# A change to a kernel

A Trainium2 kernel in raw Bass. Each change is traced through the code before it is run; then its result is given, and at the end why.

## The inputs

From the reference program:

~~~python
D_MODEL = 1024
BATCH = 1
SEQ = 256
DEPTH = 2
NORM_EPS = 1e-6
CONV_WIDTH = 4
DN_HEADS = 4
DN_HEAD_DIM = 128
DN_WIDTH = DN_HEADS * DN_HEAD_DIM
DN_CHUNK = 64
MB_HEADS = 4
MB_HEAD_DIM = 128
MB_WIDTH = MB_HEADS * MB_HEAD_DIM
MB_BLOCK = 256
MB_TOP_K = 3
MB_QUERY_BLOCK = 16
MB_SCALE = MB_HEAD_DIM ** -0.5
ROPE_THETA = 500000.0
ROPE_DIMS = MB_HEAD_DIM // 4
LRU_WIDTH = 512
LRU_GROUPS = 8
LRU_GROUP_DIM = LRU_WIDTH // LRU_GROUPS
LRU_C = 8.0
N_BRANCH = 3
FFN_HIDDEN = -(-8 * D_MODEL // (3 * 256)) * 256
IN_SPLIT_WIDTHS = (DN_WIDTH, DN_WIDTH, DN_WIDTH, DN_WIDTH, DN_HEADS, DN_HEADS,
                   MB_WIDTH, MB_WIDTH, MB_WIDTH, LRU_WIDTH, LRU_WIDTH, N_BRANCH * D_MODEL)
IN_COLS = sum(IN_SPLIT_WIDTHS)
kernel_name = 'hybrid_deltanet_moba_rglru_block'
~~~

The reference program's inputs, by name, type and shape:

~~~text
x: float32 [1, 256, 1024]
norm_mix: float32 [2, 1024]
w_in: float32 [2, 1024, 7688]
b_gate: float32 [2, 3072]
dn_conv: float32 [2, 4, 1536]
dn_a_log: float32 [2, 4]
dn_dt_bias: float32 [2, 4]
dn_norm: float32 [2, 128]
dn_out: float32 [2, 512, 1024]
mb_out: float32 [2, 512, 1024]
lru_conv_w: float32 [2, 4, 512]
lru_conv_b: float32 [2, 512]
lru_w_r: float32 [2, 8, 64, 64]
lru_b_r: float32 [2, 512]
lru_w_i: float32 [2, 8, 64, 64]
lru_b_i: float32 [2, 512]
lru_lambda: float32 [2, 512]
lru_out: float32 [2, 512, 1024]
w_o: float32 [2, 1024, 1024]
norm_ffn: float32 [2, 1024]
ffn_in: float32 [2, 1024, 5632]
ffn_down: float32 [2, 2816, 1024]
norm_final: float32 [1024]
~~~

## The kernel

This version passes the check below. Parts that the changes do not touch are left out, as marked.

~~~python
from contextlib import ExitStack
import numpy as np
import concourse.bass as bass
from concourse import mybir
F32 = mybir.dt.float32
F32R = mybir.dt.float32r
I32 = mybir.dt.int32
ALU = mybir.AluOpType
ACT = mybir.ActivationFunctionType
AX = mybir.AxisListType.X
P = 128
D = 1024
T = 256
L = 2
HEADS = 4
HD = 128
CHUNK = 64
NCH = T // CHUNK
TAPS = 4
EPS = 1e-6
FFN = 2816
KT = D // P
HALF = 1024
C_IN = 30
C_Y = 6
C_WO = 4
PAIRS = FFN // 256
C_FFN = 3 * PAIRS
CH = C_IN + C_Y + C_WO + C_FFN
NH = 2 * CH
FFN0 = C_IN + C_Y + C_WO
RING = 5
AHEAD = RING - 1
TQ, TK, TV, TMQ, TMK, TMV, TLX, TLY, TZ, TG = 0, 4, 8, 12, 16, 20, 24, 28, 32, 36
NT = 60
OFF = {}
def _place(names):
    at = 0
    for name, n in names:
        OFF[name] = at
        at += n
    return at
NPAR = _place([("wab", KT * 8), ("conv", 16 * TAPS), ("convb", 4), ("br", 4), ("bi", 4), ("lam", 4),
               ("dnorm", 1), ("bg", 24), ("alog", 4), ("dtb", 4), ("wr", 512), ("wi", 512)])
CON = {}
# ... lines 46 to 51 left out
NCON = _at
class Signal:
    def __init__(self, sem, name, known):
        self.sem, self.name = sem, name
        self.base, self.per, self.marks = known.get(name, (0, 0, {}))
        self.n, self.new, self.start = 0, {}, 0
        self.layer = None
    def up(self, step=None):
        self.n += 1
        if step is not None:
            self.new[step] = self.n
        return self.sem, 1
    def open_layer(self):
        self.start, self.n = self.n, 0
        self.pre, self.new = self.new, {}
    def at(self, l, step, prev=False):
        n = self.base + self.marks.get(step, 1)
        if prev:
            return self.sem, l * self.per + (n - self.per)
        return self.sem, l * self.per + n
    def last(self, l, back=0):
        return self.sem, (l * self.per + self.base if l is not None else 0) + self.n - back
    def learnt(self):
        return (self.start, self.n, self.new)
def build(nc, wstream, params, consts, norms, x_in, out, known):
    ctx = ExitStack()
    with ctx:
        def sb(name, shape, dt=F32):
            return ctx.enter_context(nc.sbuf_tensor(name, shape, dt))
        def sem(name):
            return ctx.enter_context(nc.semaphore(name))
# ... lines 83 to 88 left out
        proj = sb("proj", [P, NT, T])
# ... lines 90 to 94 left out
        rstd = sb("rstd", [P, T])
        tmp = sb("tmp", [P, 2, 2 * T])
        tmq = sb("tmq", [P, 2 * T])
        Tm = sb("Tm", [P, 8, CHUNK])
        Rm = sb("Rm", [P, 8, CHUNK])
        attnT = sb("attnT", [P, 8, CHUNK])
        Vb = sb("Vb", [P, 8, HD])
        Kend = sb("Kend", [P, 8, HD])
# ... lines 103 to 105 left out
        bank = [ctx.enter_context(nc.psum_tensor(f"bank{i}", [P, 512], F32)) for i in range(8)]
# ... lines 107 to 110 left out
        PE = Signal(sem("tensor_done"), "pe", known)
        DV = Signal(sem("vector_done"), "dv", known)
        AC = Signal(sem("scalar_done"), "ac", known)
        signals = (PE, DV, AC)
        block = ctx.enter_context(nc.Block())
        def c_(name, n=None, p=slice(0, P)):
            return con[p, CON[name]:CON[name] + n]
        def p_(name, i=0, n=1, p=slice(0, P)):
            return par[p, OFF[name] + i:OFF[name] + i + n]
        sm = {}
        at = 0
# ... lines 122 to 128 left out
        def tiles(t, n, p=slice(0, P)):
            return proj[p, t:t + n, :]
        def flat(ap):
            return ap.rearrange("p a b -> p (a b)")
        def mat(t):
            return flat(tiles(t, 2)).rearrange("p (g c) -> p g c", g=8)
        def over(ap, n):
            return ap.unsqueeze(1).broadcast_to([ap.shape[0], n, ap.shape[1]])
        def each(ap, n):
            return ap.unsqueeze(2).broadcast_to([ap.shape[0], ap.shape[1], n])
        SQ, EG, E1, E2, LM, LT = 48, 44, 36, 38, 40, 42
        CM, XM = 8, 10
        PR, PT, VTOK = 48, 54, 44
        S0, WB, VN = 8, 16, 18
        XC, TR, TI, A0, UU, HS = 12, 52, 48, 24, 20, 52
        MIX = 0
        lower, upper = slice(0, 64), slice(64, 128)
        halves = ((0, lower), (1, upper))
        def Sst(i):
            return flat(tiles(S0 + 2 * i, 2)).rearrange("p (h e) -> p h e", h=HEADS)
        Wb = flat(tiles(WB, 2)).rearrange("p (h e) -> p h e", h=HEADS)
        vnb = flat(tiles(VN, 2)).rearrange("p (h e) -> p h e", h=HEADS)
        def b3(i, g):
            return bank[i][:, :].rearrange("p (g c) -> p g c", g=g)
        def ffn_of(c):
            i = c - FFN0
            if i < 2:
                return ("gate", "up")[i], 0
            if i == C_FFN - 1:
                return "down", PAIRS - 1
            j, r = divmod(i - 2, 3)
            return (("gate", j + 1), ("up", j + 1), ("down", j))[r]
        CONV_AT = (3, 5, 7, 9, 11, 15)
        uses = (NH - 1) // RING
        assert NH - 1 == uses * RING
        LAST = NH - 1
        XRAW, XSPLIT = 56, 4
        def raw_of(m):
            return flat(tiles(XRAW, 4)) if m == LAST else raw[:, m % RING, :]
        def whi_of(m):
            return flat(bhi[:, XSPLIT:XSPLIT + 4, :]) if m == LAST else whi[:, m % RING, :]
        def wlo_of(m):
            return flat(blo[:, XSPLIT:XSPLIT + 4, :]) if m == LAST else wlo[:, m % RING, :]
        def landed(l, m, nxt=False):
            if m == LAST:
                return loaded_last, 16 * (l + 1)
            return loaded_raw[m % RING], 16 * (l * uses + m // RING + 1 + (uses if nxt else 0))
        def last_user(m):
            return LAST - RING + m
        @block.sync
        def _(sp):
            def load(g, m):
                sp.dma_start(raw_of(m), wstream[g, :, (m % 2) * HALF:(m % 2 + 1) * HALF]).then_inc(
                    loaded_last if m == LAST else loaded_raw[m % RING], 16)
# ... lines 183 to 208 left out
        def _(pe):
            def products(dst, wcol, m, hi, lo, first, last):
                pe.matmul(dst, whi_of(m)[:, wcol], hi, start=first, stop=False, skip_group_check=True)
                pe.matmul(dst, whi_of(m)[:, wcol], lo, start=False, stop=False, skip_group_check=True)
                return pe.matmul(dst, wlo_of(m)[:, wcol], hi, start=False, stop=last, skip_group_check=True)
            def wait_split(l, k):
                if k < AHEAD:
                    pe.wait_ge(*DV.at(l, ("lo_next", k), prev=True))
                else:
                    pe.wait_ge(*DV.at(l, ("lo", k)))
            def cols(j):
                return slice(j * P, (j + 1) * P)
            def by_output(l, k, dst, start_kt, act_wait=None):
                for i in range(4):
                    kt = start_kt + i
                    if act_wait is not None:
                        act_wait(kt)
                    if i == 3:
                        early_waits(l, k)
                    for n in range(2):
                        ins = products(dst[:, n * T:(n + 1) * T], cols(2 * i + n), k,
                                       ahi[:, kt, :], alo[:, kt, :], kt == 0 and n == 0, kt == KT - 1)
                ins.then_inc(*PE.up(("bulk", k)))
            def y_half(k, base):
                c = k // 2 - C_IN
                br = c % 3
                for i in range(2):
                    kt = (k % 2) * 2 + i
                    for n in range(4):
                        ins = products(bank[base + n // 2][:, (n % 2) * T:(n % 2 + 1) * T], cols(4 * i + n), k,
                                       bhi[:, 4 * br + kt, :], blo[:, 4 * br + kt, :],
                                       kt == 0 and n % 2 == 0, kt == 3)
                ins.then_inc(*PE.up(("bulk", k)))
            def by_contraction(k, hi, lo, first, last):
                for n in range(8):
                    ins = products(bank[4 + n // 2][:, (n % 2) * T:(n % 2 + 1) * T], cols(n), k, hi, lo,
                                   first and n % 2 == 0, last)
                    if last and n % 2:
                        ins.then_inc(*PE.up(("acc", k, n // 2)))
                if not last:
                    ins.then_inc(*PE.up(("bulk", k)))
                else:
                    PE.new[("bulk", k)] = PE.n
            def early_waits(l, k):
                if k == 18:
                    pe.wait_ge(*DV.at(l, "knorm"))
                if k == 20:
                    pe.wait_ge(*DV.at(l, "lmat"))
                if 24 <= k <= 33:
                    i, part = divmod(k - 24, 2)
                    pe.wait_ge(*DV.at(l, ("xcopy", i) if part else ("level", i)))
                if 34 < k <= 45 and (k - 34) % 3 == 1:
                    pe.wait_ge(*DV.at(l, ("w", (k - 34) // 3)))
            def exact(dst, lhsT, rhs, start=True, stop=True):
                return pe.matmul(dst, lhsT, rhs, start=start, stop=stop, skip_group_check=True)
            def norm_sum(l, step):
                pe.wait_ge(*DV.at(l, (step, "acc")))
                for m in range(2):
                    for i in range(2):
                        ins = exact(bank[2][:, m:m + 1], tmq[:, i * T + m * P:i * T + (m + 1) * P], c_("ones", 1), i == 0, i == 1)
                ins.then_inc(*PE.up((step, "sum")))
            def spread(dst, col, m):
                return exact(dst[:, m * P:(m + 1) * P], col.broadcast_to([P, P]), c_("ident", P))
            def norm_spread(l, step):
                pe.wait_ge(*DV.at(l, (step, "nr")))
                for m in range(2):
                    ins = spread(bank[2], sm["nr"][:, m:m + 1], m)
                ins.then_inc(*PE.up((step, "spread")))
            def side(l, k):
                if k == 1:
                    pe.wait_ge(loaded_con, 16)
                    norm_sum(l, "mix")
                    pe.wait_ge(*DV.at(l, "wab"))
# ... lines 282 to 286 left out
                        ins = pe.matmul(dst, wabl[:, w], ahi[:, kt, :], start=False, stop=kt == KT - 1, skip_group_check=True)
                    ins.then_inc(*PE.up("ab"))
                    norm_spread(l, "mix")
                if k == 2:
                    norm_spread(l, "mix")
                if k == 3:
                    pe.wait_ge(*DV.at(l, "abrows"))
                    for m in range(2):
                        ins = exact(bank[3][:, T + 8 * m:T + 8 * m + 8], proj[0:8, EG, m * P:(m + 1) * P], c_("ident", 8, slice(0, 8)))
# ... lines 296 to 362 left out
                        ins.then_inc(*PE.up(("TX", i)))
                if k == 26:
                    pe.wait_ge(*DV.at(l, "rope"))
                    pe.wait_ge(*DV.at(l, "vb"))
                    for h in range(HEADS):
                        exact(b3(5, 4)[:, h, :], proj[:, TMQ + h, 0:P], proj[:, TMK + h, 0:P])
                        ins = exact(bank[3 + h // 2][:, (h % 2) * T:(h % 2 + 1) * T], proj[:, TMQ + h, P:T], proj[:, TMK + h, :])
# ... lines 370 to 444 left out
            with pe.Fori(0, L) as l:
                for k in range(NH):
# ... lines 447 to 449 left out
                    elif half == 0:
                        wait_split(l, k + 1)
                    if c < C_IN:
                        if c >= 2 and half == 0:
                            pe.wait_ge(*DV.at(l, ("evac", c - 2)))
                        aw = None
                        if c == 0:
                            aw = lambda kt: pe.wait_ge(*DV.at(l, ("mix", "lo", kt // 2), prev=True)) if kt % 2 == 0 else None
                        by_output(l, k, bank[c % 2], 4 * half, aw)
                        side(l, k)
                    elif c < C_IN + C_Y:
                        i = c - C_IN
                        if half == 0:
                            if i == 0:
                                pe.wait_ge(*DV.at(l, ("evac", 29)))
                                pe.wait_ge(*DV.at(l, "dn_out"))
                            if i == 2:
# ... lines 467 to 477 left out
                    else:
# ... lines 479 to 482 left out
                            t = 2 * (j % 2) + half
                            by_contraction(k, bhi[:, t, :], blo[:, t, :], j == 0 and half == 0, j == PAIRS - 1 and half == 1)
                        else:
                            if half == 0 and j > 0:
                                pe.wait_ge(*DV.at(l, (kind, j - 1)))
                            aw = None
                            if kind == "gate" and j == 0:
                                aw = lambda kt: pe.wait_ge(*DV.at(l, ("ffn", "lo", kt // 2))) if kt % 2 == 0 else None
                            by_output(l, k, bank[kind == "up"], 4 * half, aw)
                            if kind == "gate" and j == 0 and half == 1:
                                norm_sum(l, "ffn")
                            if kind == "up" and j == 0 and half == 0:
                                norm_spread(l, "ffn")
            pe.wait_ge(*DV.at(L - 1, "last_acc"))
            for m in range(2):
# ... lines 498 to 504 left out
        PE_FINAL = PE.base + L * PE.per + 1
        @block.scalar
        def _(act):
            def hi(l, m, nxt=False):
                act.wait_ge(*landed(l, m, nxt))
                if l is not None and m >= RING:
                    act.wait_ge(*PE.at(l, ("bulk", m - RING)))
                elif l is not None and nxt:
                    act.wait_ge(*PE.at(l, ("bulk", last_user(m))))
                elif l is not None:
                    act.wait_ge(*PE.at(l, ("bulk", last_user(m)), prev=True))
                act.copy(whi_of(m), raw_of(m)).then_inc(*AC.up(("hi_next" if nxt or l is None else "hi", m)))
            def x_norm(l, step, nidx):
                def squares(p):
                    act.activation(tiles(SQ + 2 * p, 2), x[:, 2 * p:2 * p + 2, :], ACT.Square).then_inc(*AC.up((step, "sq", p)))
# ... lines 520 to 534 left out
                else:
                    for m in range(AHEAD):
                        act.wait_ge(loaded_raw[m], 16)
                        act.copy(whi[:, m, :], raw[:, m, :]).then_inc(*AC.up(("hi_next", m)))
                    for p in range(4):
                        squares(p)
            def side(l, k):
                if k == 0:
                    act.wait_ge(loaded_par, l * 16 + 16)
                    act.copy(wabh[:, :], p_("wab", 0, 64)).then_inc(*AC.up("wabh"))
                    act.activation(sm["anex"], p_("alog", 0, 4), ACT.Exp).then_inc(*AC.up("anex"))
                if k == 5:
                    act.wait_ge(*DV.at(l, "aabs"))
                    act.activation(sm["e"], sm["vabs"], ACT.Exp, scale=-1.0).then_inc(*AC.up())
                    act.activation(sm["bcol"], sm["bcol"], ACT.Tanh, scale=0.5).then_inc(*AC.up("aexp"))
                if k in CONV_AT:
                    c = CONV_AT.index(k)
                    act.wait_ge(*DV.at(l, ("conv", c)))
                    act.activation(tmq[:, :], tmp[:, c % 2, :], ACT.Tanh, scale=0.5).then_inc(*AC.up(("tanh", c)))
                if k - 1 in CONV_AT and k - 1 <= CONV_AT[3]:
                    c = CONV_AT.index(k - 1)
                    act.wait_ge(*DV.at(l, ("silu", c)))
                    act.activation(tiles(SQ + 2 * c, 2), tiles(2 * c, 2), ACT.Square).then_inc(*AC.up(("sq", c)))
                if k + 1 in CONV_AT:
                    c = CONV_AT.index(k + 1)
                    act.wait_ge(*DV.at(l, ("evac", c)))
                    if c >= 2:
                        act.wait_ge(*DV.at(l, ("silu", c - 2)))
                    for i in range(2):
                        act.activation(tmp[:, c % 2, i * T:(i + 1) * T], proj[:, 2 * c + i, :], ACT.Copy,
                                       scale=p_("conv", TAPS * (2 * c + i) + 3)).then_inc(*AC.up(("tap", c)))
                if k in (27, 28):
                    act.wait_ge(*DV.at(l, ("evac", k - 15)))
                    if k == 27:
                        act.wait_ge(*PE.at(l, "scores"))
                    for t in (0, 1) if k == 27 else (2, 3):
                        act.activation(proj[:, XC + t, :], proj[:, TLX + t, :], ACT.Identity, bias=p_("convb", t),
                                       scale=p_("conv", TAPS * (12 + t) + 3)).then_inc(*AC.up(("xtap", t // 2)))
                if k == 10:
                    act.wait_ge(*DV.at(l, "dif"))
                    act.activation(sm["egl"], proj_last(), ACT.Exp).then_inc(*AC.up())
                    for h in range(2):
                        act.activation(flat(tiles(EG + 2 * h, 2)), bank[4 + h][:, :], ACT.Exp).then_inc(*AC.up())
                    AC.new["eg"] = AC.n
                    act.activation(mat(E1), mat(E1), ACT.Exp).then_inc(*AC.up())
                    act.activation(mat(E2), mat(E2), ACT.Exp, scale=-1.0).then_inc(*AC.up())
                    act.activation(sm["kes"], sm["kes"], ACT.Exp).then_inc(*AC.up())
                    act.activation(sm["sneg"], sm["gcol"], ACT.Exp).then_inc(*AC.up("decays"))
                if k == 28:
# ... lines 584 to 651 left out
                if k % 2 == 0 and 18 <= c <= 29:
                    act.wait_ge(*DV.at(l, ("evac", c)))
                    for i in range(2):
                        t = 2 * c + i
                        act.activation(proj[:, t, :], proj[:, t, :], ACT.Tanh, bias=sm["bgh"][:, t - TG:t - TG + 1],
                                       scale=0.5).then_inc(*AC.up())
                    AC.new[("gates", c)] = AC.n
                if 66 <= k <= 72 and (k - 66) % 6 == 0:
                    for f in range(2):
                        i = 2 * ((k - 66) // 6) + f
                        act.wait_ge(*DV.at(l, ("mixf", i)))
                        act.activation(ahi[:, 2 * i:2 * i + 2, :], tiles(MIX + 2 * i, 2), ACT.Copy, scale=0.5).then_inc(*AC.up(("mixhi", i)))
                if k == 2 * FFN0:
                    x_norm(l, "ffn", l * 2 + 1)
                if k > 2 * FFN0 and k % 2 == 0:
                    kind, j = ffn_of(k // 2 - 1)
                    s = 8 * (j % 2)
                    if kind == "gate":
                        act.wait_ge(*DV.at(l, ("gate", j)))
                        act.activation(tiles(s + 2, 2), tiles(s, 2), ACT.Tanh, scale=0.5).then_inc(*AC.up(("ftanh", j)))
                    if kind == "up":
                        act.wait_ge(*DV.at(l, ("hidf", j)))
                        act.activation(bhi[:, 2 * (j % 2):2 * (j % 2) + 2, :], tiles(s + 6, 2), ACT.Copy, scale=0.5).then_inc(*AC.up(("hidhi", j)))
            def proj_last():
                return sm["egl"]
# ... lines 677 to 694 left out
        def _(dv):
            def step(ins, name=None):
                ins.then_inc(*DV.up(name))
                return DV.n
            def settle(l, back=0):
                dv.wait_ge(*DV.last(l, back))
            def lo(l, m, nxt=False):
                if l is None:
                    dv.wait_ge(AC.sem, AC.first[("hi_next", m)])
                else:
                    dv.wait_ge(*AC.at(l, ("hi_next" if nxt else "hi", m)))
                dv.tensor_tensor(wlo_of(m), raw_of(m), whi_of(m), ALU.subtract)\
                  .then_inc(*DV.up(("lo_next" if nxt or l is None else "lo", m)))
            def rsqrt(l, src, y, n, scale, eps, done):
                w, u = sm["n0"][:, 0:n], sm["n1"][:, 0:n]
                step(dv.tensor_scalar(w if len(src.shape) == 2 else w.rearrange("p (t m) -> p t m", m=2), src, scale, eps, ALU.mult, ALU.add))
                settle(l)
                step(dv.tensor_scalar(y.bitcast(I32), w.bitcast(I32), -0.5, float(0x5F3759DF), ALU.mult, ALU.add))
                for i in range(3):
                    settle(l)
                    step(dv.scalar_tensor_tensor(out=u, in0=y, scalar=-0.5, in1=y, op0=ALU.mult, op1=ALU.mult))
                    settle(l)
                    step(dv.tensor_tensor(u, u, w, ALU.mult))
                    settle(l)
                    step(dv.scalar_tensor_tensor(out=y, in0=u, scalar=1.5, in1=y, op0=ALU.add, op1=ALU.mult), done if i == 2 else None)
# ... lines 720 to 738 left out
            def conv(l, srcs, dsts, ws, done):
                for s in (1, 2, 3):
                    for i in range(2):
                        if s > 1:
                            settle(l, 1)
                        step(dv.scalar_tensor_tensor(out=dsts[i][:, s:T], in0=srcs[i][:, 0:T - s], scalar=par[:, ws[i] + 3 - s:ws[i] + 4 - s],
                                                     in1=dsts[i][:, s:T], op0=ALU.mult, op1=ALU.add), done)
            def x_add(l, step_name, k, p):
                dv.wait_ge(*PE.at(l, ("acc", k, p)))
                step(dv.tensor_tensor(flat(x[:, 2 * p:2 * p + 2, :]), bank[4 + p][:, :], flat(x[:, 2 * p:2 * p + 2, :]), ALU.add),
                     (step_name, "x", p))
            def x_norm(l, name, nidx, p):
                if l is None:
                    dv.wait_ge(AC.sem, AC.first[(name, "hi", p)])
                else:
                    dv.wait_ge(*AC.at(l, (name, "hi", p)))
                for i in range(2):
                    step(dv.scalar_tensor_tensor(out=alo[:, 2 * p + i, :], in0=x[:, 2 * p + i, :],
                                                 scalar=nrm[:, bass.ds(nidx * KT + 2 * p + i, 1)],
                                                 in1=ahi[:, 2 * p + i, :].bitcast(F32), op0=ALU.mult, op1=ALU.subtract))
                DV.new[(name, "lo", p)] = DV.n
            def x_update(l, name, k, nidx):
                for p in range(5):
                    if p < 4:
                        x_add(l, name, k, p)
                    if p >= 1:
                        x_norm(l, name, nidx, p - 1)
            def add_squares(l, name, done, prev=False):
                dv.wait_ge(*AC.at(l, (name, "sq", 1), prev=prev))
                step(dv.tensor_tensor(tmq[:, :], flat(tiles(SQ, 2)), flat(tiles(SQ + 2, 2)), ALU.add))
                for p in (2, 3):
                    dv.wait_ge(*AC.at(l, (name, "sq", p), prev=prev))
                    settle(l)
                    step(dv.tensor_tensor(tmq[:, :], tmq[:, :], flat(tiles(SQ + 2 * p, 2)), ALU.add), done)
            def rnorm(l, name):
                dv.wait_ge(*PE.at(l, (name, "sum")))
                rsqrt(l, bank[2][:, 0:2], sm["nr"], 2, 1.0 / D, EPS, (name, "nr"))
            def rstd_copy(l, name):
                dv.wait_ge(*PE.at(l, (name, "spread")))
                step(dv.tensor_copy(rstd[:, :], bank[2][:, 0:T]), (name, "rstd"))
            def evacuate(l, k):
                c = k // 2 - 1
                if k % 2 == 0 and 0 <= c < C_IN:
                    dv.wait_ge(*PE.at(l, ("bulk", k - 1)))
                    if c == 0:
                        settle(l)
                    step(dv.tensor_tensor(tiles(2 * c, 2), bank[c % 2][:, :].rearrange("p (a b) -> p a b", a=2),
                                          over(rstd[:, :], 2), ALU.mult), ("evac", c))
            def side(l, k):
                if k == 0:
# ... lines 789 to 825 left out
                if k in (16, 17):
                    if k == 17:
                        dv.wait_ge(*DV.at(l, ("evac", 7)))
                    dv.wait_ge(*PE.at(l, ("rbc", k - 16)))
                    for i in range(2):
                        t = flat(tiles(4 * (k - 16) + 2 * i, 2))
                        step(dv.tensor_tensor(t, t, bank[(6, 4)[k - 16] + i][:, :], ALU.mult), "knorm")
                if k in CONV_AT:
                    c = CONV_AT.index(k)
                    dv.wait_ge(*AC.at(l, ("tap", c)))
                    conv(l, [proj[:, 2 * c + i, :] for i in range(2)], [tmp[:, c % 2, i * T:(i + 1) * T] for i in range(2)],
                         [OFF["conv"] + TAPS * (2 * c + i) for i in range(2)], ("conv", c))
                if k - 1 in CONV_AT:
                    c = CONV_AT.index(k - 1)
                    dv.wait_ge(*AC.at(l, ("tanh", c)))
                    step(dv.scalar_tensor_tensor(out=flat(tiles(2 * c, 2)), in0=tmq[:, :], scalar=1.0, in1=tmp[:, c % 2, :],
                                                 op0=ALU.add, op1=ALU.mult), ("silu", c))
                if k == 10:
                    dv.wait_ge(*PE.at(l, "gbc"))
                    step(dv.tensor_copy(sm["gcol"], bank[3][:, 0:8]))
                    settle(l)
# ... lines 847 to 851 left out
                            step(dv.tensor_tensor(sm["kes"][pa, gs], gb[:, :, 63], sm["gcol"][pa, gs], ALU.subtract))
                    for b in range(2):
                        step(dv.tensor_copy(sm["egl"][:, 8 * b:8 * b + 8], bank[4 + b][:, 63:512:64]))
                    settle(l)
                    step(dv.tensor_scalar(mat(E1), mat(LM), 0.0, None, ALU.min))
                    step(dv.tensor_scalar(mat(E2), mat(LM), 0.0, None, ALU.max), "dif")
                if k == 12:
                    dv.wait_ge(*AC.at(l, "decays"))
                    step(dv.tensor_tensor(mat(E1), mat(E1), over(c_("upin", 64), 8), ALU.mult))
                    step(dv.tensor_tensor(mat(E2), mat(E2), over(c_("low", 64), 8), ALU.mult))
# ... lines 862 to 864 left out
                    step(dv.tensor_scalar(sm["mx"], sm["bcol"], 0.5, None, ALU.mult))
# ... lines 866 to 872 left out
                    step(dv.tensor_scalar(sm["rqk"][:, 0:8], sm["rqk"][:, 0:8], HD ** -0.5, None, ALU.mult), "rqk")
                if k == 19:
                    dv.wait_ge(*PE.at(l, "kk"))
                    step(dv.tensor_tensor(mat(LM), b3(6, 8), mat(E2), ALU.mult), "lmat")
                    step(dv.tensor_tensor(attnT[:, :, :], b3(7, 8), mat(E1), ALU.mult))
                    step(dv.tensor_tensor(tiles(TQ, 4), tiles(TQ, 4), tiles(EG, 4), ALU.mult))
                if k == 21:
                    dv.wait_ge(*PE.at(l, "lt"))
                    step(dv.tensor_copy(mat(LT), b3(2, 8)))
                    step(dv.tensor_tensor(Tm[:, :, :], mat(LM), over(c_("low1", 64), 8), ALU.mult))
                    settle(l)
                    step(dv.tensor_tensor(Rm[:, :, :], mat(LT), over(c_("up1", 64), 8), ALU.mult))
                    step(dv.tensor_tensor(Tm[:, :, :], over(c_("eye", 64), 8), Tm[:, :, :], ALU.subtract))
                    settle(l)
                    step(dv.tensor_tensor(Rm[:, :, :], over(c_("eye", 64), 8), Rm[:, :, :], ALU.subtract))
                if k == 22:
                    dv.wait_ge(*PE.at(l, "vT"))
                    for i in range(2):
                        step(dv.tensor_tensor(Vb[:, 4 * i:4 * i + 4, :], b3(4 + i, 4), each(sm["mx"][:, 4 * i:4 * i + 4], HD), ALU.mult), "vb")
                    step(dv.tensor_tensor(mat(CM), mat(LT), over(c_("up2", 64), 8), ALU.mult), ("level", 0))
                if k == 23:
                    dv.wait_ge(*PE.at(l, "kT"))
                    for i in range(2):
                        step(dv.tensor_tensor(Kend[:, 4 * i:4 * i + 4, :], b3(6 + i, 4), each(sm["kes"][:, 4 * i:4 * i + 4], HD), ALU.mult), "kend")
                if 25 <= k <= 34:
                    i, part = divmod(k - 25, 2)
                    if part == 0:
# ... lines 900 to 907 left out
                        step(dv.tensor_tensor(Rm[:, :, :], Rm[:, :, :], b3(7, 8), ALU.subtract), ("level", i + 1))
# ... lines 909 to 938 left out
                    step(dv.tensor_reduce(sm["mx"][:, 0:4], p0, AX, ALU.max))
                    step(dv.tensor_reduce(sm["mx"][:, 4:8], pr[:, 512:1536].rearrange("p (h k) -> p h k", h=4), AX, ALU.max))
                    settle(l)
                    step(dv.tensor_scalar(sm["mx"], sm["mx"], -(HD ** -0.5), None, ALU.mult), "rowmax")
# ... lines 943 to 981 left out
                    dv.wait_ge(*AC.at(l, "tanh_i"))
                    step(dv.scalar_tensor_tensor(out=tiles(TI, 4), in0=tiles(TI, 4), scalar=1.0, in1=tiles(XC, 4),
                                                 op0=ALU.add, op1=ALU.mult))
                if k == 38:
                    dv.wait_ge(*AC.at(l, "a0"))
                    settle(l)
                    step(dv.scalar_tensor_tensor(out=tiles(HSM, 4), in0=tiles(A0, 4), scalar=1.0,
# ... lines 989 to 1014 left out
                    dv.wait_ge(*AC.at(l, "lruhi"))
                    step(dv.scalar_tensor_tensor(out=blo[:, 8:12, :], in0=tiles(TI, 4), scalar=0.25, in1=bhi[:, 8:12, :].bitcast(F32),
                                                 op0=ALU.mult, op1=ALU.subtract), "lru_out")
                if k == 37:
                    dv.wait_ge(*AC.at(l, "tz"))
                    step(dv.scalar_tensor_tensor(out=tiles(TZ, 4), in0=tiles(TMV, 4), scalar=1.0, in1=tiles(TZ, 4),
                                                 op0=ALU.add, op1=ALU.mult), "zsilu")
# ... lines 1022 to 1063 left out
                if k > 2 * FFN0 and k % 2 == 0:
                    kind, j = ffn_of(k // 2 - 1)
                    s = 8 * (j % 2)
                    if kind != "down":
                        dv.wait_ge(*PE.at(l, ("bulk", k - 1)))
                    if kind == "gate":
                        if j == 0:
                            settle(l)
                        step(dv.tensor_tensor(tiles(s, 2), bank[0][:, :].rearrange("p (a b) -> p a b", a=2),
                                              over(rstd[:, :], 2), ALU.mult), ("gate", j))
                    if kind == "up":
                        step(dv.tensor_tensor(tiles(s + 4, 2), bank[1][:, :].rearrange("p (a b) -> p a b", a=2),
                                              over(rstd[:, :], 2), ALU.mult), ("up", j))
                        dv.wait_ge(*AC.at(l, ("ftanh", j)))
                        step(dv.scalar_tensor_tensor(out=tiles(s + 2, 2), in0=tiles(s + 2, 2), scalar=1.0, in1=tiles(s, 2),
                                                     op0=ALU.add, op1=ALU.mult))
# ... lines 1080 to 1085 left out
            HSM = UU
# ... lines 1087 to 1094 left out
            DV.open_layer()
            with dv.Fori(0, L) as l:
                for k in range(NH):
                    early = k in (2, 2 * FFN0 + 2)
                    if early:
                        name = "mix" if k == 2 else "ffn"
                        rnorm(l, name)
                        lo(l, k + AHEAD)
                        rstd_copy(l, name)
                    evacuate(l, k)
                    side(l, k)
                    if early or k == 2 * FFN0 - 1:
                        continue
                    if k == 2 * FFN0:
                        lo(l, k - 1 + AHEAD)
# ... lines 1110 to 1114 left out
            DV.n_end = DV.n
            dv.wait_ge(*AC.at(L, ("mix", "sq", 1), prev=True))
            step(dv.tensor_tensor(tmq[:, :], flat(tiles(SQ, 2)), flat(tiles(SQ + 2, 2)), ALU.add))
            for p in (2, 3):
                dv.wait_ge(*AC.at(L, ("mix", "sq", p), prev=True))
                settle(L - 1)
                step(dv.tensor_tensor(tmq[:, :], tmq[:, :], flat(tiles(SQ + 2 * p, 2)), ALU.add), "last_acc")
# ... lines 1122 to 1130 left out
def _columns(w):
    return np.concatenate([w[:, :, 0:1536], w[:, :, 2056:4616], w[:, :, 1536:2048], w[:, :, 4616:]], axis=2)
def _constants():
    con = np.zeros((P, NCON), np.float32)
    def put(name, a):
        con[:a.shape[0], CON[name]:CON[name] + a.shape[1]] = a
# ... lines 1137 to 1144 left out
    half = HD // 8
# ... lines 1146 to 1156 left out
    def level(r, c, s):
        return ((r // (2 * s) == c // (2 * s)) & (r % (2 * s) >= s) & (c % (2 * s) < s)).astype(np.float32)
# ... lines 1159 to 1162 left out
def kernel(x, norm_mix, w_in, b_gate, dn_conv, dn_a_log, dn_dt_bias, dn_norm, dn_out, mb_out,
# ... lines 1164 to 1167 left out
    A = np.asarray
# ... lines 1169 to 1186 left out
    def put(name, a):
        par[:, :a.shape[1], OFF[name]:OFF[name] + a.shape[2]] = a
    def tiled(a, n):
        return A(a).reshape(L, n, P).transpose(0, 2, 1)
# ... lines 1191 to 1213 left out
    for _ in range(3):
        nc = bacc.Bacc("TRN2", target_bir_lowering=False, num_devices=1)
        args = [nc.dram_tensor(n, a.shape, mybir.dt.from_np(a.dtype), kind="ExternalInput").ap() for n, a in arrays.items()]
        o = nc.dram_tensor("out_dram", (P, KT, T), F32, kind="ExternalOutput").ap()
# ... lines 1218 to 1222 left out
~~~

## The check

Each version is built for the chip and then run in the instruction-level simulator with its race detector on. The run must end, and the outputs must be finite and agree with the reference within bounds. A version can fail by a data race, a semaphore race, a deadlock, NaN or inf, wrong values, a read of memory that it has not written, or a refusal by the build. The simulator fills memory that was never written with NaN and refuses most reads of bytes that still belong to an earlier tile.

## Change 1, to the kernel above

~~~diff
--- before.py
+++ after.py
@@ -158,7 +158,7 @@
                 return "down", PAIRS - 1
             j, r = divmod(i - 2, 3)
             return (("gate", j + 1), ("up", j + 1), ("down", j))[r]
-        CONV_AT = (3, 5, 7, 9, 11, 15)
+        CONV_AT = (5, 6, 8, 10, 12, 15)
         uses = (NH - 1) // RING
         assert NH - 1 == uses * RING
         LAST = NH - 1
@@ -169,6 +169,10 @@
             return flat(bhi[:, XSPLIT:XSPLIT + 4, :]) if m == LAST else whi[:, m % RING, :]
         def wlo_of(m):
             return flat(blo[:, XSPLIT:XSPLIT + 4, :]) if m == LAST else wlo[:, m % RING, :]
+        def gate_bank(j):
+            return bank[3 if j == 1 else 0]
+        def in_bank(c):
+            return bank[4 if c == 2 else c % 2]
         def landed(l, m, nxt=False):
             if m == LAST:
                 return loaded_last, 16 * (l + 1)
@@ -275,7 +279,7 @@
                     ins = spread(bank[2], sm["nr"][:, m:m + 1], m)
                 ins.then_inc(*PE.up((step, "spread")))
             def side(l, k):
-                if k == 1:
+                if k == 2:
                     pe.wait_ge(loaded_con, 16)
                     norm_sum(l, "mix")
                     pe.wait_ge(*DV.at(l, "wab"))
@@ -287,9 +291,8 @@
                         ins = pe.matmul(dst, wabl[:, w], ahi[:, kt, :], start=False, stop=kt == KT - 1, skip_group_check=True)
                     ins.then_inc(*PE.up("ab"))
                     norm_spread(l, "mix")
-                if k == 2:
+                if k == 3:
                     norm_spread(l, "mix")
-                if k == 3:
                     pe.wait_ge(*DV.at(l, "abrows"))
                     for m in range(2):
                         ins = exact(bank[3][:, T + 8 * m:T + 8 * m + 8], proj[0:8, EG, m * P:(m + 1) * P], c_("ident", 8, slice(0, 8)))
@@ -363,7 +366,7 @@
                         ins.then_inc(*PE.up(("TX", i)))
                 if k == 26:
                     pe.wait_ge(*DV.at(l, "rope"))
-                    pe.wait_ge(*DV.at(l, "vb"))
+                    pe.wait_ge(*AC.at(l, "vb"))
                     for h in range(HEADS):
                         exact(b3(5, 4)[:, h, :], proj[:, TMQ + h, 0:P], proj[:, TMK + h, 0:P])
                         ins = exact(bank[3 + h // 2][:, (h % 2) * T:(h % 2 + 1) * T], proj[:, TMQ + h, P:T], proj[:, TMK + h, :])
@@ -450,12 +453,12 @@
                     elif half == 0:
                         wait_split(l, k + 1)
                     if c < C_IN:
-                        if c >= 2 and half == 0:
+                        if c > 2 and half == 0:
                             pe.wait_ge(*DV.at(l, ("evac", c - 2)))
                         aw = None
                         if c == 0:
                             aw = lambda kt: pe.wait_ge(*DV.at(l, ("mix", "lo", kt // 2), prev=True)) if kt % 2 == 0 else None
-                        by_output(l, k, bank[c % 2], 4 * half, aw)
+                        by_output(l, k, in_bank(c), 4 * half, aw)
                         side(l, k)
                     elif c < C_IN + C_Y:
                         i = c - C_IN
@@ -483,15 +486,15 @@
                             t = 2 * (j % 2) + half
                             by_contraction(k, bhi[:, t, :], blo[:, t, :], j == 0 and half == 0, j == PAIRS - 1 and half == 1)
                         else:
-                            if half == 0 and j > 0:
+                            if half == 0 and j > (kind == "gate"):
                                 pe.wait_ge(*DV.at(l, (kind, j - 1)))
                             aw = None
                             if kind == "gate" and j == 0:
                                 aw = lambda kt: pe.wait_ge(*DV.at(l, ("ffn", "lo", kt // 2))) if kt % 2 == 0 else None
-                            by_output(l, k, bank[kind == "up"], 4 * half, aw)
+                            by_output(l, k, bank[1] if kind == "up" else gate_bank(j), 4 * half, aw)
                             if kind == "gate" and j == 0 and half == 1:
                                 norm_sum(l, "ffn")
-                            if kind == "up" and j == 0 and half == 0:
+                            if kind == "up" and j == 0 and half == 1:
                                 norm_spread(l, "ffn")
             pe.wait_ge(*DV.at(L - 1, "last_acc"))
             for m in range(2):
@@ -547,6 +550,14 @@
                     act.wait_ge(*DV.at(l, "aabs"))
                     act.activation(sm["e"], sm["vabs"], ACT.Exp, scale=-1.0).then_inc(*AC.up())
                     act.activation(sm["bcol"], sm["bcol"], ACT.Tanh, scale=0.5).then_inc(*AC.up("aexp"))
+                if k + 1 in CONV_AT:
+                    c = CONV_AT.index(k + 1)
+                    act.wait_ge(*DV.at(l, ("evac", c)))
+                    if c >= 2:
+                        act.wait_ge(*DV.at(l, ("silu", c - 2)))
+                    for i in range(2):
+                        act.activation(tmp[:, c % 2, i * T:(i + 1) * T], proj[:, 2 * c + i, :], ACT.Copy,
+                                       scale=p_("conv", TAPS * (2 * c + i) + 3)).then_inc(*AC.up(("tap", c)))
                 if k in CONV_AT:
                     c = CONV_AT.index(k)
                     act.wait_ge(*DV.at(l, ("conv", c)))
@@ -555,14 +566,14 @@
                     c = CONV_AT.index(k - 1)
                     act.wait_ge(*DV.at(l, ("silu", c)))
                     act.activation(tiles(SQ + 2 * c, 2), tiles(2 * c, 2), ACT.Square).then_inc(*AC.up(("sq", c)))
-                if k + 1 in CONV_AT:
-                    c = CONV_AT.index(k + 1)
-                    act.wait_ge(*DV.at(l, ("evac", c)))
-                    if c >= 2:
-                        act.wait_ge(*DV.at(l, ("silu", c - 2)))
-                    for i in range(2):
-                        act.activation(tmp[:, c % 2, i * T:(i + 1) * T], proj[:, 2 * c + i, :], ACT.Copy,
-                                       scale=p_("conv", TAPS * (2 * c + i) + 3)).then_inc(*AC.up(("tap", c)))
+                if k == 21:
+                    act.wait_ge(*PE.at(l, "lt"))
+                    act.copy(mat(LT), b3(2, 8)).then_inc(*AC.up("ltcopy"))
+                if k in (22, 23):
+                    name, dst, scale, b = (("vb", Vb, "mx", 4), ("kend", Kend, "kes", 6))[k - 22]
+                    act.wait_ge(*PE.at(l, ("vT", "kT")[k - 22]))
+                    for g in range(8):
+                        act.activation(dst[:, g, :], b3(b + g // 4, 4)[:, g % 4, :], ACT.Copy, scale=sm[scale][:, g:g + 1]).then_inc(*AC.up(name))
                 if k in (27, 28):
                     act.wait_ge(*DV.at(l, ("evac", k - 15)))
                     if k == 27:
@@ -570,7 +581,7 @@
                     for t in (0, 1) if k == 27 else (2, 3):
                         act.activation(proj[:, XC + t, :], proj[:, TLX + t, :], ACT.Identity, bias=p_("convb", t),
                                        scale=p_("conv", TAPS * (12 + t) + 3)).then_inc(*AC.up(("xtap", t // 2)))
-                if k == 10:
+                if k == 11:
                     act.wait_ge(*DV.at(l, "dif"))
                     act.activation(sm["egl"], proj_last(), ACT.Exp).then_inc(*AC.up())
                     for h in range(2):
@@ -666,9 +677,9 @@
                 if k > 2 * FFN0 and k % 2 == 0:
                     kind, j = ffn_of(k // 2 - 1)
                     s = 8 * (j % 2)
-                    if kind == "gate":
-                        act.wait_ge(*DV.at(l, ("gate", j)))
-                        act.activation(tiles(s + 2, 2), tiles(s, 2), ACT.Tanh, scale=0.5).then_inc(*AC.up(("ftanh", j)))
+                    for i in (0,) if (kind, j) == ("up", 0) else (j,) if kind == "gate" and j else ():
+                        act.wait_ge(*DV.at(l, ("gate", i)))
+                        act.activation(tiles(8 * (i % 2) + 2, 2), tiles(8 * (i % 2), 2), ACT.Tanh, scale=0.5).then_inc(*AC.up(("ftanh", i)))
                     if kind == "up":
                         act.wait_ge(*DV.at(l, ("hidf", j)))
                         act.activation(bhi[:, 2 * (j % 2):2 * (j % 2) + 2, :], tiles(s + 6, 2), ACT.Copy, scale=0.5).then_inc(*AC.up(("hidhi", j)))
@@ -777,12 +788,11 @@
                 dv.wait_ge(*PE.at(l, (name, "spread")))
                 step(dv.tensor_copy(rstd[:, :], bank[2][:, 0:T]), (name, "rstd"))
             def evacuate(l, k):
-                c = k // 2 - 1
-                if k % 2 == 0 and 0 <= c < C_IN:
-                    dv.wait_ge(*PE.at(l, ("bulk", k - 1)))
+                for c in (0, 1) if k == 4 else (k // 2 - 1,) if k % 2 == 0 and k > 4 and k // 2 <= C_IN else ():
+                    dv.wait_ge(*PE.at(l, ("bulk", 2 * c + 1)))
                     if c == 0:
                         settle(l)
-                    step(dv.tensor_tensor(tiles(2 * c, 2), bank[c % 2][:, :].rearrange("p (a b) -> p a b", a=2),
+                    step(dv.tensor_tensor(tiles(2 * c, 2), in_bank(c)[:, :].rearrange("p (a b) -> p a b", a=2),
                                           over(rstd[:, :], 2), ALU.mult), ("evac", c))
             def side(l, k):
                 if k == 0:
@@ -830,17 +840,17 @@
                     for i in range(2):
                         t = flat(tiles(4 * (k - 16) + 2 * i, 2))
                         step(dv.tensor_tensor(t, t, bank[(6, 4)[k - 16] + i][:, :], ALU.mult), "knorm")
+                if k - 1 in CONV_AT:
+                    c = CONV_AT.index(k - 1)
+                    dv.wait_ge(*AC.at(l, ("tanh", c)))
+                    step(dv.scalar_tensor_tensor(out=flat(tiles(2 * c, 2)), in0=tmq[:, :], scalar=1.0, in1=tmp[:, c % 2, :],
+                                                 op0=ALU.add, op1=ALU.mult), ("silu", c))
                 if k in CONV_AT:
                     c = CONV_AT.index(k)
                     dv.wait_ge(*AC.at(l, ("tap", c)))
                     conv(l, [proj[:, 2 * c + i, :] for i in range(2)], [tmp[:, c % 2, i * T:(i + 1) * T] for i in range(2)],
                          [OFF["conv"] + TAPS * (2 * c + i) for i in range(2)], ("conv", c))
-                if k - 1 in CONV_AT:
-                    c = CONV_AT.index(k - 1)
-                    dv.wait_ge(*AC.at(l, ("tanh", c)))
-                    step(dv.scalar_tensor_tensor(out=flat(tiles(2 * c, 2)), in0=tmq[:, :], scalar=1.0, in1=tmp[:, c % 2, :],
-                                                 op0=ALU.add, op1=ALU.mult), ("silu", c))
-                if k == 10:
+                if k == 11:
                     dv.wait_ge(*PE.at(l, "gbc"))
                     step(dv.tensor_copy(sm["gcol"], bank[3][:, 0:8]))
                     settle(l)
@@ -855,7 +865,7 @@
                     settle(l)
                     step(dv.tensor_scalar(mat(E1), mat(LM), 0.0, None, ALU.min))
                     step(dv.tensor_scalar(mat(E2), mat(LM), 0.0, None, ALU.max), "dif")
-                if k == 12:
+                if k == 17:
                     dv.wait_ge(*AC.at(l, "decays"))
                     step(dv.tensor_tensor(mat(E1), mat(E1), over(c_("upin", 64), 8), ALU.mult))
                     step(dv.tensor_tensor(mat(E2), mat(E2), over(c_("low", 64), 8), ALU.mult))
@@ -873,27 +883,21 @@
                     step(dv.tensor_scalar(sm["rqk"][:, 0:8], sm["rqk"][:, 0:8], HD ** -0.5, None, ALU.mult), "rqk")
                 if k == 19:
                     dv.wait_ge(*PE.at(l, "kk"))
+                    settle(l)
                     step(dv.tensor_tensor(mat(LM), b3(6, 8), mat(E2), ALU.mult), "lmat")
                     step(dv.tensor_tensor(attnT[:, :, :], b3(7, 8), mat(E1), ALU.mult))
                     step(dv.tensor_tensor(tiles(TQ, 4), tiles(TQ, 4), tiles(EG, 4), ALU.mult))
                 if k == 21:
-                    dv.wait_ge(*PE.at(l, "lt"))
-                    step(dv.tensor_copy(mat(LT), b3(2, 8)))
+                    dv.wait_ge(*DV.at(l, "lmat"))
                     step(dv.tensor_tensor(Tm[:, :, :], mat(LM), over(c_("low1", 64), 8), ALU.mult))
                     settle(l)
+                    step(dv.tensor_tensor(Tm[:, :, :], over(c_("eye", 64), 8), Tm[:, :, :], ALU.subtract))
+                if k == 22:
+                    dv.wait_ge(*AC.at(l, "ltcopy"))
                     step(dv.tensor_tensor(Rm[:, :, :], mat(LT), over(c_("up1", 64), 8), ALU.mult))
-                    step(dv.tensor_tensor(Tm[:, :, :], over(c_("eye", 64), 8), Tm[:, :, :], ALU.subtract))
-                    settle(l)
-                    step(dv.tensor_tensor(Rm[:, :, :], over(c_("eye", 64), 8), Rm[:, :, :], ALU.subtract))
-                if k == 22:
-                    dv.wait_ge(*PE.at(l, "vT"))
-                    for i in range(2):
-                        step(dv.tensor_tensor(Vb[:, 4 * i:4 * i + 4, :], b3(4 + i, 4), each(sm["mx"][:, 4 * i:4 * i + 4], HD), ALU.mult), "vb")
-                    step(dv.tensor_tensor(mat(CM), mat(LT), over(c_("up2", 64), 8), ALU.mult), ("level", 0))
-                if k == 23:
-                    dv.wait_ge(*PE.at(l, "kT"))
-                    for i in range(2):
-                        step(dv.tensor_tensor(Kend[:, 4 * i:4 * i + 4, :], b3(6 + i, 4), each(sm["kes"][:, 4 * i:4 * i + 4], HD), ALU.mult), "kend")
+                    step(dv.tensor_tensor(mat(CM), mat(LT), over(c_("up2", 64), 8), ALU.mult))
+                    settle(l, 1)
+                    step(dv.tensor_tensor(Rm[:, :, :], over(c_("eye", 64), 8), Rm[:, :, :], ALU.subtract), ("level", 0))
                 if 25 <= k <= 34:
                     i, part = divmod(k - 25, 2)
                     if part == 0:
@@ -1015,7 +1019,7 @@
                     dv.wait_ge(*AC.at(l, "lruhi"))
                     step(dv.scalar_tensor_tensor(out=blo[:, 8:12, :], in0=tiles(TI, 4), scalar=0.25, in1=bhi[:, 8:12, :].bitcast(F32),
                                                  op0=ALU.mult, op1=ALU.subtract), "lru_out")
-                if k == 37:
+                if k == 39:
                     dv.wait_ge(*AC.at(l, "tz"))
                     step(dv.scalar_tensor_tensor(out=tiles(TZ, 4), in0=tiles(TMV, 4), scalar=1.0, in1=tiles(TZ, 4),
                                                  op0=ALU.add, op1=ALU.mult), "zsilu")
@@ -1066,11 +1070,11 @@
                     s = 8 * (j % 2)
                     if kind != "down":
                         dv.wait_ge(*PE.at(l, ("bulk", k - 1)))
-                    if kind == "gate":
-                        if j == 0:
+                    for i in (0,) if (kind, j) == ("up", 0) else (j,) if kind == "gate" and j else ():
+                        if i == 0:
                             settle(l)
-                        step(dv.tensor_tensor(tiles(s, 2), bank[0][:, :].rearrange("p (a b) -> p a b", a=2),
-                                              over(rstd[:, :], 2), ALU.mult), ("gate", j))
+                        step(dv.tensor_tensor(tiles(8 * (i % 2), 2), gate_bank(i)[:, :].rearrange("p (a b) -> p a b", a=2),
+                                              over(rstd[:, :], 2), ALU.mult), ("gate", i))
                     if kind == "up":
                         step(dv.tensor_tensor(tiles(s + 4, 2), bank[1][:, :].rearrange("p (a b) -> p a b", a=2),
                                               over(rstd[:, :], 2), ALU.mult), ("up", j))
@@ -1095,15 +1099,13 @@
             DV.open_layer()
             with dv.Fori(0, L) as l:
                 for k in range(NH):
-                    early = k in (2, 2 * FFN0 + 2)
-                    if early:
-                        name = "mix" if k == 2 else "ffn"
-                        rnorm(l, name)
-                        lo(l, k + AHEAD)
-                        rstd_copy(l, name)
+                    if k in (3, 2 * FFN0 + 2):
+                        rnorm(l, "mix" if k == 3 else "ffn")
+                    if k in (4, 2 * FFN0 + 4):
+                        rstd_copy(l, "mix" if k == 4 else "ffn")
                     evacuate(l, k)
                     side(l, k)
-                    if early or k == 2 * FFN0 - 1:
+                    if k == 2 * FFN0 - 1:
                         continue
                     if k == 2 * FFN0:
                         lo(l, k - 1 + AHEAD)
~~~

### Trace

1. Hunks in order.
 - CONV_AT becomes (5, 6, 8, 10, 12, 15).
 - gate_bank and in_bank are new: bank 3 for gate 1, bank 4 for c == 2.
 - PE side: norm_sum and ab go to k 2, the second spread joins the k 3 block, and the k 26 wait on "vb" goes from DV to AC.
 - PE loop: c == 2 loses its evac wait and uses bank 4. Gate 1 loses its wait and uses bank 3. The ffn spread moves to up 0, half 1.
 - ACT: tap goes before tanh. ltcopy (bank 2 to LT), vb (banks 4, 5) and kend (banks 6, 7) are new. The decays go to k 11 and tanh of gate 0 goes to the up 0 step.
 - DV: evac 0 and 1 both run at k 4. silu goes before conv, the dif block to 11, the mask block to 17, with a settle at 19. The LT, Vb and Kend work leaves, and Tm/Rm is split over k 21 and 22.
 - DV: zsilu goes from k 37 to 39. Gate 0 is evacuated at the up 0 step, rnorm runs at 3 and 82, rstd_copy at 4 and 84.

2. Norm start. PE k=2 issues the sum, then `norm_spread` waits for "nr", which DV produces at k=3 after waiting for the sum. DV k=2 needs nothing from that spread in the printed lines. PE k=3 issues the second spread, whose mark is the last one recorded. DV k=4 waits for it, copies rstd, then waits for bulk 1 and bulk 3, both issued before PE's k=3 side work. No printed cycle. The lines producing "abrows" are left out.

3. Banks for c=0, 1, 2. PE k=4 writes bank 4 while banks 0 and 1 hold c=0 and c=1. Is bank 4 still being read by the previous layer's x_add? PE k=0 waits for ("mix","lo",p) of the previous pass, and in DV order those follow the x_add of bank 4+p. c=3 waits for evac 1 before bank 1, and c=4 waits for evac 2 before bank 0, which is after evac 0. These close. The later gbc write of bank 4 lies in unprinted lines.

4. Convolutions. ACT k=4: tap 0 after evac 0 (DV k=4). ACT k=5: tap 1, then tanh 0 after conv 0. DV k=6: silu 0 reads tmq, then conv 1. ACT k=6 tanh 1 overwrites tmq only after conv 1, later than silu 0 on DV. Middle: tap 2 at ACT 7 overwrites tmp[0] after silu 0. Last: tap 5 at ACT 14 waits for evac 5 (DV 12) and silu 3 (DV 11), and silu 5 is at DV 16. Placing silu before conv on DV is what makes the adjacent steps 5 and 6 safe. No cycle and no overwrite.

5. ACT copies. `act.copy(mat(LT), b3(2, 8))` waits for PE "lt", and DV k=22 waits for "ltcopy" before reading LT. Is mx ready for vb? PE waits for "lmat" at k=20 before that side work, lmat is DV k=19, mx is written earlier on DV, and ACT waited for "lt" at 21. So mx is ready. Per-partition fp32 scales and PSUM reads are legal on ScalarE. The Trainium skill's PSUM page bars two engines from one bank and quadrant at once. PE k=26 waits for AC "vb" before reusing banks 4 and 5. The rowmax write of mx follows the scores, which follow that wait.

6. kend in banks 6 and 7 has no printed wait on AC. A DV lo for a later half waits for an ACT hi, which probably orders xcopy 0 after it, but the ACT loop lines are left out. Not decided here.

7. Level start. DV k=22: Rm product, CM product, `settle(l, 1)` leaves only CM outstanding, so the Rm subtraction reads a finished product. Its mark "level 0" comes after CM and Tm. Good.

8. FFN. k=80,81 gate 0; 82,83 up 0; 84,85 gate 1. DV 82: nr after the sum. PE 83: spread. DV 84: rstd, settle, gate 0 from bank 0, then up 0 from bank 1. ACT at 84 gives ftanh 0 from tiles(0, 2), which DV waits for. Gate 1 goes to bank 3 without overwriting bank 0, and DV 86 reads `gate_bank(1)`, bank 3. Gate 2 at PE 90 waits for gate 1, hence gate 0. The last gate, j=10, uses bank 0 after waiting for gate 9. Closed.

9. The mask block at 17 runs before its printed reader at 19, where the new settle covers the same-engine read. Whether anything unprinted reads it between 12 and 17 cannot be told.

10. zsilu at k=39: `out=tiles(TZ, 4), in0=tiles(TMV, 4), scalar=1.0, in1=tiles(TZ, 4)` after "tz". TMV is 20, so tanh of z lies in proj tiles 20 to 23. Who else writes tiles 20 to 23 between 37 and 39? The k == 38 block has `out=tiles(HSM, 4), in0=tiles(A0, 4)`. The line `HSM = UU` gives HSM = 20, from `XC, TR, TI, A0, UU, HS = 12, 52, 48, 24, 20, 52`. That is tiles 20 to 23 in full.

11. Before the change DV read the tanh at k=37 and overwrote it at k=38. Now DV k=38 waits for "a0", writes an RG-LRU quantity over tiles 20 to 23, and only at k=39 computes (that + 1) * z into TZ. The wait for "tz" shows only that tanh was written at some time; it does not restore it. Every layer is affected, in all four z tiles, so the DeltaNet gate is not silu(z). The operand is finite.

12. Could this show as a race first? ACT's tz write against DV's k=38 write is ordered only if tz precedes a0 on ACT, and an ACT step working in tiles 20 to 23 after k=38 might meet the k=39 read. Both need unprinted lines. The overwrite itself holds on DV's own program order, on every schedule.

13. Weighing: banks, convolutions and FFN close; kend and the unprinted DV lines are only possible faults. The certain one is the zsilu read of tiles already reused. The forecast is finite but wrong outputs, with a data race around the same tiles as the next candidate.

Verdict before the run: it gives wrong values (chance of passing: 7 in 100).

### Result

The version failed with a data race.

~~~text
RaceCondition: Single-core race (core 0)
WRITE(proj) without proper synchronization with prior op READ(proj) which is PE instruction #646, but this WRITE is only synchronized with PE instructions through #645.
Prior Instruction I-2208 :  PE Matmult wait:S[vector_done]>=R[PE_tmp_2205] out=[dt.float32@bank4_set:[[512, 128], [1, 128]]] in=[dt.float32@con_set:[[1728, 128], [1, 128]], dt.float32@proj_set+2048:[[15360, 128], [1, 128]]] start_tensor_calc=True stop_tensor_calc=True is_transpose=True tile_size=(128, 128) tile_position=(0, 0) 
Current Instruction I-8192 : DVE TensorTensor out=[dt.float32@proj_set+2048:[[15360, 128], [1, 512]]] in=[dt.float32@proj_set+10752:[[15360, 128], [1, 512]], dt.float32@con_set+1408:[[1728, 128], [0, 8], [1, 64]]] op=AluOpType.mult  update:S[vector_done]++1
~~~

## Trying a fix

The message sets a DVE write against an earlier PE read: instruction #646, beyond #645, the last one the write is synchronized with. A tile of `proj` holds 256 elements, so offset 2048 is tile 8 and 10752 is tile 42. The write is the k=22 product of `mat(LT)` into `mat(CM)`. The read is a transpose of `TV` (also 8) into bank 4, which is the "vT" work. Vb moved to ACT and took `PE.at(l, "vT")` with it; "ltcopy" covers only "lt". DV needs its own "vT" wait before the CM write. Waiting for AC "vb" would also order it, but needlessly covers the copies. Separately, steps 10 and 11 hold: `HSM = UU` overwrites tiles 20 to 23 at k=38, so the zsilu line must return to 37.

~~~diff
--- before.py
+++ after.py
@@ -896,4 +896,5 @@
                     dv.wait_ge(*AC.at(l, "ltcopy"))
                     step(dv.tensor_tensor(Rm[:, :, :], mat(LT), over(c_("up1", 64), 8), ALU.mult))
+                    dv.wait_ge(*PE.at(l, "vT"))
                     step(dv.tensor_tensor(mat(CM), mat(LT), over(c_("up2", 64), 8), ALU.mult))
                     settle(l, 1)
@@ -1020,5 +1021,5 @@
                     step(dv.scalar_tensor_tensor(out=blo[:, 8:12, :], in0=tiles(TI, 4), scalar=0.25, in1=bhi[:, 8:12, :].bitcast(F32),
                                                  op0=ALU.mult, op1=ALU.subtract), "lru_out")
-                if k == 39:
+                if k == 37:
                     dv.wait_ge(*AC.at(l, "tz"))
                     step(dv.scalar_tensor_tensor(out=tiles(TZ, 4), in0=tiles(TMV, 4), scalar=1.0, in1=tiles(TZ, 4),
~~~

The "vT" mark follows all the V transposes, so both CM tiles are free when DV writes them, and ACT keeps its copies. The old kernel waited for "vT" at the same DV step, so no cycle is expected. No semaphore's total per layer changes. With zsilu at 37, the tanh is read before k=38 reuses its tiles. The remaining risk is kend in banks 6 and 7, whose ordering before the level products likely rests on left-out hi and lo lines. Chance of passing: 73 in 100.

The patched version passed the check.

The run confirms that the two edits together pass; neither was tested alone, and the patched version was not run on a chip. The "vT" wait cures the race and leaves the Rm product ahead of it. "so the zsilu line must return to 37" is too strong: it has to run before the block that writes `tiles(HSM, 4)`, which could move later instead. The patch gives up the move of zsilu to 39. That "vT" marks all V transposes rests on left-out lines.

## Why change 1 failed

The passing kernel ran `dv.wait_ge(*PE.at(l, "vT"))` at the head of its k == 22 block, ahead of the CM product. In the failing version, ACT's own wait for "vT" comes after ltcopy and gives DV nothing.

The deciding rule is in the message and in the architecture page of the Trainium skill: engines run in parallel, and unsynchronized access to the same memory is a real hazard. For zsilu, if the tanh is written before DV's k=38 write, the rule is program order on one engine: a wait for "tz" shows that the tanh was written, and cannot bring it back once DV has reused its tiles. A chip could transpose V after CM has overwritten it, corrupting Vb; not run.

The trace in hindsight. Step 7 went wrong. It closed with "so the Rm subtraction reads a finished product. ... Good.", which tests only reads that follow DV's own writes. Who still reads the tiles that CM overwrites was never asked. Step 1 recorded "The LT, Vb and Kend work leaves" without listing the waits inside that block. The printed code sufficed to raise the question, though the V transposes are left out: `TV` and `CM` are both 8, and the deleted wait stood ahead of the Vb products and the CM product in the same block.

Steps 10 and 11 found a second fault: by the printed lines zsilu and the k=38 block use the same tiles, and k=39 comes after the write. On ACT, in left-out lines, "tz" comes after "a0", so DV's wait for "a0" does not show that the tanh is already there to be overwritten, and "on every schedule" in step 12 is too strong. Its effect on the values was not run alone; the patched version removes it by putting zsilu back at 37. Step 13 wrongly ranked it above every race and called the rest only possible. A missing order that the detector sees at the first such write is reported before outputs are compared.

To carry over. When work such as a PSUM evacuation moves to another engine, list the waits removed with it and ask which later writes of the old engine they protected, reused tiles of the matmul's source included (here `TV` and `CM`).
